# A change to a kernel

A Trainium2 kernel in raw Bass. Each change is traced through the code before it is run; then its result is given, and at the end why.

## The inputs

From the reference program:

~~~python
D_MODEL = 2048
BATCH = 1
SEQ = 256
DEPTH = 1
N_ATTN_HEADS = 8
HEAD_DIM = 128
D_ATTN = N_ATTN_HEADS * HEAD_DIM
D_CONV = D_MODEL - D_ATTN
D_MIX = D_ATTN + D_CONV
D_IN = 3 * D_ATTN + 2 * D_CONV
DILATED_BRANCHES = ((128, 1), (512, 4), (2048, 16))
BLK = 128
CONV_WIDTH = 31
D_FF = ((-(-8 * D_MODEL // 3) + 255) // 256) * 256
D_PLE = 256
EPS = 1e-6
kernel_name = "hymba_dilated_attn_conformer_conv_hybrid"
_drawn_inputs = setup_inputs
def setup_inputs(seed: int = 0) -> dict:
    key = jax.random.key(seed)
    ks = jax.random.split(key, 20)
    def nrm(k, shape, scale):
        return jax.random.normal(k, shape, jnp.float32) * scale
    def gain(k, n):
        return 1.0 + 0.02 * jax.random.normal(k, (DEPTH, n), jnp.float32)
    return {
        "x": nrm(ks[0], (BATCH, SEQ, D_MODEL), 1.0),
        "p": nrm(ks[1], (DEPTH, BATCH, SEQ, D_PLE), 1.0),
        "g_mix": gain(ks[2], D_MODEL),
        "w_in": nrm(ks[3], (DEPTH, D_MODEL, D_IN), D_MODEL ** -0.5),
        "w_dw": nrm(ks[4], (DEPTH, CONV_WIDTH, 1, D_CONV), CONV_WIDTH ** -0.5),
        "b_dw": nrm(ks[5], (DEPTH, D_CONV), 0.02),
        "g_conv_ln": gain(ks[6], D_CONV),
        "b_conv_ln": nrm(ks[7], (DEPTH, D_CONV), 0.02),
        "w_out": nrm(ks[8], (DEPTH, D_MIX, D_MODEL), D_MIX ** -0.5),
        "g_ffn": gain(ks[9], D_MODEL),
        "w_gate": nrm(ks[10], (DEPTH, D_MODEL, D_FF), D_MODEL ** -0.5),
        "w_up": nrm(ks[11], (DEPTH, D_MODEL, D_FF), D_MODEL ** -0.5),
        "w_down": nrm(ks[12], (DEPTH, D_FF, D_MODEL), D_FF ** -0.5),
        "g_ple": gain(ks[13], D_MODEL),
        "w_pgate": nrm(ks[14], (DEPTH, D_MODEL, D_MODEL), D_MODEL ** -0.5),
        "b_pgate": nrm(ks[15], (DEPTH, D_MODEL), 0.02),
        "w_ple": nrm(ks[16], (DEPTH, D_PLE, D_MODEL), D_PLE ** -0.5),
        "g_final": 1.0 + 0.02 * jax.random.normal(ks[17], (D_MODEL,), jnp.float32),
    }
def setup_inputs(seed=0):
    import zlib
    import numpy as np
    out = dict(_drawn_inputs(seed))
    spreads = {}
    factors = {'g_mix': 5.547,
     'b_dw': 10.19,
     'g_conv_ln': 18.975,
     'b_conv_ln': 19.963,
     'g_ffn': 4.358,
     'g_ple': 64.0,
     'b_pgate': 64.0,
     'g_final': 8.0}
    for name, (base, spread) in spreads.items():
        noise = np.random.default_rng([zlib.crc32(name.encode()), seed]).standard_normal(out[name].shape)
        drawn = base * np.exp(spread * noise) if base else spread * noise
        out[name] = __import__('jax').numpy.asarray(drawn.astype(out[name].dtype))
    for name, factor in factors.items():
        out[name] = (out[name] * factor).astype(out[name].dtype)
    return out
~~~

## The kernel

This version passes the check below. Parts that the changes do not touch are left out, as marked.

~~~python
import concourse.bass as bass
from concourse import mybir
from contextlib import ExitStack
F32 = mybir.dt.float32
F32R = mybir.dt.float32r
I32 = mybir.dt.int32
ALU = mybir.AluOpType
ACT = mybir.ActivationFunctionType
AX = mybir.AxisListType
P = 128
T = 256
TT = T // P
D = 2048
KC = D // P
NP = 512
HEADS, DH = 8, 128
D_ATTN = HEADS * DH
D_CONV = D - D_ATTN
CC = D_CONV // P
TAPS = 31
PAD = TAPS - 1
D_FF = 5632
FP = D_FF // NP
D_PLE = 256
EPS = 1e-6
SCALE = float(DH) ** -0.5
NEG = -1e30
IN0 = 0
# ... lines 29 to 37 stand in the diff
PLE0 = LOOP0 + PER_LOOP * LOOPS
DOWN0 = PLE0 + 4
PG0 = DOWN0 + 8
END = PG0 + 32
# ... lines 42 to 63 stand in the diff
    out_rows = out[0].rearrange("(t p) d -> p t d", p=P)
    p_rows = p[0, 0].rearrange("(t p) d -> p t d", p=P)
    def by_rows(w):
# ... lines 67 to 69 left out
    with ExitStack() as ctx:
        def sb(name, shape, dt=F32):
            return ctx.enter_context(nc.sbuf_tensor(name, shape, dt))
        def sem(name):
            return ctx.enter_context(nc.semaphore(name))
        w_raw = sb("w_raw", [P, RAW, 4, NP])
        w_hi = sb("w_hi", [P, SLOTS, 2, NP], F32R)
        w_lo = sb("w_lo", [P, SLOTS, 2, NP], F32R)
        nT_hi = sb("nT_hi", [P, KC, T], F32R)
        nT_lo = sb("nT_lo", [P, KC, T], F32R)
        oT_hi = sb("oT_hi", [P, KC, T], F32R)
        oT_lo = sb("oT_lo", [P, KC, T], F32R)
# ... lines 82 to 85 left out
        mean_w = sb("mean_w", [P, P])
# ... lines 87 to 92 left out
        sq = sb("sq", [P, 4, TT, 4])
        msq = sb("msq", [P, 5, TT])
        rstd = sb("rstd", [P, 5, TT])
        power = sb("power", [P, TT])
# ... lines 97 to 110 left out
        conv = part(6384, CC, T)
# ... lines 112 to 119 left out
        p_raw = part(6384, TT, D_PLE)
        taps_raw = part(6896, D_CONV)
        par_raw = part(7920, P)
        swish = part(0, TT, NP)
        act = part(1024, TT, NP)
        gate_p = part(0, TT, NP)
        pw = part(2048, TT, D)
        b_rows = part(6144, D)
        gf_rows = part(8192, D)
# ... lines 129 to 140 stand in the diff
        consts_ready, ident_ready, pad_ready, dist_ready = sem("consts_ready"), sem("ident_ready"), sem("pad_ready"), sem("dist_ready")
        par_turned, par_ready = sem("par_turned"), sem("par_ready")
        small_turned, taps_ready, pleT_hi_ready, pleT_ready = sem("small_turned"), sem("taps_ready"), sem("pleT_hi_ready"), sem("pleT_ready")
        mask_step = sem("mask_step")
        hT_done, nT_hi_ready, nT_ready = sem("hT_done"), sem("nT_hi_ready"), sem("nT_ready")
        sq_ready, sum_ready, msq_ready, rstd_ready = sem("sq_ready"), sem("sum_ready"), sem("msq_ready"), sem("rstd_ready")
        rb_spread, rb_ready = sem("rb_spread"), sem("rb_ready")
        gate_c_ready, u_ready = sem("gate_c_ready"), sem("u_ready")
        conv_step = sem("conv_step")
        mean_ready, centered, dev_squared, var_ready = sem("mean_ready"), sem("centered"), sem("dev_squared"), sem("var_ready")
        ln_spread, ln_scaled, ln_silu, convT_hi_ready, convT_ready = sem("ln_spread"), sem("ln_scaled"), sem("ln_silu"), sem("convT_hi_ready"), sem("convT_ready")
        scores_ready, masked_ready, ntop_ready, exp_ready = sem("scores_ready"), sem("masked_ready"), sem("ntop_ready"), sem("exp_ready")
        den_ready, rden_ready, prob_ready = sem("den_ready"), sem("rden_ready"), sem("prob_ready")
        probT_turned, probT_ready, o_done, oT_hi_ready, oT_ready = sem("probT_turned"), sem("probT_ready"), sem("o_done"), sem("oT_hi_ready"), sem("oT_ready")
# ... lines 155 to 189 stand in the diff
                        n += 1
            for w in (w_gate_v, w_up_v):
                for k in range(4):
                    load(n, w[:, 4 * k:4 * k + 4, 0:NP])
                    n += 1
            sp.wait_ge(convT_ready, 2)
            sp.wait_ge(oT_ready, HEADS)
            sp.dma_start(b_rows, b_pgate[0].partition_broadcast(P)).then_inc(rows_loaded, 16)
# ... lines 198 to 205 left out
            for c in range(2):
                load(n, w_ple_v[:, :, 2 * c * NP:2 * (c + 1) * NP],
                     dst=w_raw[:, n % RAW].rearrange("p (k f) n -> p k (f n)", f=2))
                n += 1
            for c in range(4):
                load(n, w_down_v[:, 4 * LOOPS:4 * LOOPS + 4, c * NP:(c + 1) * NP])
                n += 1
            for c in range(4):
                for k in range(4):
# ... lines 215 to 224 stand in the diff
            nc.gpsimd.memset(mean_w[:, :], 1.0 / D_CONV).then_inc(consts_ready, 1)
            nc.gpsimd.memset(power[:, :], -0.5).then_inc(consts_ready, 1)
            pool.wait_ge(ident_ready, 1)
            nc.gpsimd.affine_select(out=ident[:, :], in_=ident[:, :], compare_op=ALU.not_equal, fill=1.0,
                                    base=0, pattern=[[-1, P]], channel_multiplier=1).then_inc(ident_ready, 1)
# ... lines 230 to 253 stand in the diff
            for c in range(3):
                pool.wait_ge(sq_ready, 8 * 3 + 2 * (c + 1))
# ... lines 256 to 273 stand in the diff
                                         accum_out=sq[:, norm, t, c:c + 1]).then_inc(sq_ready, 1)
                    squares[0] += 1
            def gain_hi(norm, g_at, c, banks):
                sc.wait_ge(hT_done, 4 * norm + c + 1)
# ... lines 278 to 281 left out
            def exps(hd):
                sc.wait_ge(ntop_ready, hd + 1)
                if hd >= 2:
                    sc.wait_ge(probT_turned, hd - 1)
                for lo, hi, t in ((0, P, 0), (P, 384, 1)):
# ... lines 287 to 303 stand in the diff
                for g in range(2):
                    if m == 16 * (g + 1):
                        sc.wait_ge(panel_read, 2 * g + 2)
# ... lines 307 to 323 left out
                if m == SPREAD_AT + 1:
                    for c in range(CC):
                        if c % 2 == 0:
                            sc.wait_ge(ln_scaled, c // 2 + 1)
                        nc.scalar.activation(conv[:, c], conv[:, c], ACT.Silu, scale=par[:, G_LN + c:G_LN + c + 1],
                                             bias=par[:, B_LN + c:B_LN + c + 1]).then_inc(ln_silu, 1)
                if m == SPREAD_AT + 2:
                    for i in range(2):
                        sc.wait_ge(ln_silu, 4 * i + 4)
# ... lines 333 to 342 stand in the diff
                for t in range(TT):
                    ins = nc.scalar.activation(swish[:, t], LOW[0][t][:, :], ACT.Silu, scale=rstd[:, 1, t:t + 1])
                ins.then_inc(swish_ready, 1)
            def act_hi(j):
                sc.wait_ge(actT_turned, j + 1)
# ... lines 348 to 355 stand in the diff
                step(m)
                if m == FFN0 + 8:
                    sc.wait_ge(rstd_ready, 3)
                    swish_of(m)
                split_hi(m + AHEAD)
            with sc.Fori(0, LOOPS) as it:
                for t in range(PER_LOOP):
                    if t == 2:
                        act_hi(it)
                    if t == 8:
                        sc.wait_ge(act_ready, it + 1)
                        swish_of(LOOP0 + 8 + PER_LOOP * it)
                    split_hi(LOOP0 + t + AHEAD, it)
            for m in range(PLE0, END):
                if m == PLE0 + 2:
                    act_hi(LOOPS)
                if m in (PLE0 + 2, PLE0 + 4):
# ... lines 373 to 379 stand in the diff
                        sc.wait_ge(panel_read, Q_DOWN_LAST + c + 1)
                        sum_squares(2, c)
                    if m == DOWN0 + 4 + 2 * c:
                        gain_hi(2, G_PLE, c, LOW[0])
                for c in range(3):
                    if m == PG0 + 8 * (c + 1):
                        sigmoid_gate(c)
# ... lines 387 to 409 stand in the diff
                    ins = nc.vector.scalar_tensor_tensor(
                        nT_lo[:, 4 * c + k], banks[k // 2][:, (k % 2) * T:(k % 2 + 1) * T],
                        par[:, g_at + 4 * c + k:g_at + 4 * c + k + 1], nT_hi[:, 4 * c + k].bitcast(F32),
                        ALU.mult, ALU.subtract)
                ins.then_inc(nT_ready, 1)
            def mean_square(norm, order):
                ve.wait_ge(sq_ready, 8 * (norm + 1))
                nc.vector.reduce_sum(msq[:, norm], sq[:, norm], axis=AX.X).then_inc(sum_ready, 1)
                ve.wait_ge(sum_ready, norm + 1)
                nc.vector.tensor_scalar(msq[:, norm], msq[:, norm], 1.0 / D, EPS, ALU.mult, ALU.add).then_inc(msq_ready, 1)
            def along_tokens(n):
                return rb[:, :].unsqueeze(1).broadcast_to([P, n, T])
            def add_panel(q, c, done, it=0):
                ve.wait_ge(half_done, done + PER_LOOP * it)
                for t in range(TT):
                    cols = slice(c * NP, (c + 1) * NP)
# ... lines 426 to 474 left out
            def normalise(hd):
                ve.wait_ge(exp_ready, hd + 1)
                for lo, hi, t in ((0, P, 0), (P, 384, 1)):
                    ins = nc.vector.tensor_tensor_reduce(
                        out=prob[:, hd % 2, lo:hi], in0=prob[:, hd % 2, lo:hi], in1=count[:, lo:hi],
                        scale=1.0, scalar=0.0, op0=ALU.mult, op1=ALU.add, accum_out=den[:, hd, t:t + 1])
# ... lines 481 to 488 left out
            def take_panel(q):
# ... lines 490 to 498 left out
                for b in range(2):
                    bank = pair_of(q)[b]
                    if kind == "v":
                        ins = nc.vector.tensor_scalar(v_sb[:, b, g * NP:(g + 1) * NP], bank[:, :], rstd[:, 0, b:b + 1], None, ALU.mult)
                    else:
                        dst = {"q": qT[:, 2 * b:2 * b + 2], "k": kT[:, 2 * b:2 * b + 2], "cg": gate_c[:, 2 * b:2 * b + 2],
                               "cv": u[:, 4 * g + 2 * b:4 * g + 2 * b + 2, PAD:PAD + T]}[kind]
                        ins = nc.vector.tensor_tensor(dst, bank[:, :].rearrange("p (c t) -> p c t", c=2), along_tokens(2), ALU.mult)
                ins.then_inc(panel_read, 1)
            ve.wait_ge(par_turned, 1)
# ... lines 509 to 524 stand in the diff
                if m == 7:
                    mean_square(0, 0)
                mask_steps(m)
                if m == 9:
                    ve.wait_ge(rb_spread, 1)
                    nc.vector.tensor_copy(rb[:, :], ps[6][:, 0:T]).then_inc(rb_ready, 1)
# ... lines 531 to 534 left out
                for g in range(2):
                    if m == 16 * (g + 1) + 1:
                        ve.wait_ge(gate_c_ready, g + 1)
                        ve.wait_ge(panel_read, 2 * g + 2)
                        nc.vector.tensor_tensor(u[:, 4 * g:4 * g + 4, PAD:PAD + T], u[:, 4 * g:4 * g + 4, PAD:PAD + T],
                                                gate_c[:, :, :], ALU.mult).then_inc(u_ready, 1)
                conv_ops(m)
                for hd in range(HEADS):
                    if m == SCORES_AT[hd]:
                        row_max(hd)
                    if m == SCORES_AT[hd] + 1:
                        normalise(hd)
                    if m == VALUES_AT[hd]:
# ... lines 548 to 581 stand in the diff
                        nc.vector.tensor_tensor(oT_lo[:, HEADS + 4 * i:HEADS + 4 * i + 4], conv[:, 4 * i:4 * i + 4],
                                                oT_hi[:, HEADS + 4 * i:HEADS + 4 * i + 4].bitcast(F32), ALU.subtract).then_inc(convT_ready, 1)
            def swiglu(j, done):
                ve.wait_ge(half_done, done)
# ... lines 586 to 588 left out
                ins.then_inc(act_ready, 1)
            def act_lo(j):
                ve.wait_ge(actT_hi_ready, j + 1)
                for i in range(2):
                    ins = nc.vector.tensor_tensor(oT_lo[:, 2 * i:2 * i + 2], HIGH[0][i][:, :].rearrange("p (k t) -> p k t", k=2),
                                                  oT_hi[:, 2 * i:2 * i + 2].bitcast(F32), ALU.subtract)
# ... lines 595 to 601 stand in the diff
                for t in range(PER_LOOP):
                    if t == 2:
                        act_lo(it)
# ... lines 605 to 607 left out
                    if t in (18, 20, 22):
                        c = (t - 18) // 2
                        ve.wait_ge(panel_read, Q_DOWN + c - 3 + 4 * it)
                        add_panel(Q_DOWN + c, c, LOOP0 + t, it)
# ... lines 612 to 635 stand in the diff
            for m in range(PLE0, END):
                if m == PLE0 + 2:
                    act_lo(LOOPS)
                for c in range(4):
                    if m == DOWN0 + 2 * (c + 1):
                        ve.wait_ge(panel_read, Q_DOWN_LAST + c - 3)
                        add_panel(Q_DOWN_LAST + c, c, m)
                    if m == DOWN0 + 4 + 2 * c:
                        gain_lo(2, G_PLE, c, LOW[0])
                if m == DOWN0 + 11:
# ... lines 646 to 673 stand in the diff
                for k in range(2):
                    for t in range(TT):
                        rows = slice(t * P, (t + 1) * P)
                        start, stop = first and k == 0, last and k == 1
# ... lines 678 to 681 left out
            def columns_by_tokens(m, banks, x_hi, x_lo, first, last):
                arrived(m)
                s = m % SLOTS
                for k in range(2):
                    for c in range(4):
                        dst = banks[c // 2][:, (c % 2) * T:(c % 2 + 1) * T]
                        cols = slice(c * P, (c + 1) * P)
# ... lines 689 to 693 left out
            def turn(src, c, banks):
                for k in range(4):
                    for t in range(TT):
                        at = (k % 2) * T + t * P
# ... lines 698 to 701 left out
            def scores(hd):
# ... lines 703 to 706 left out
                bank = ps[4 + hd % 2]
# ... lines 708 to 716 left out
            def values(hd):
                g, b = hd // 4, hd % 4
                pe.wait_ge(panel_read, (7, 10)[g])
# ... lines 720 to 729 stand in the diff
                nc.tensor.matmul(ps[7][:, P:T], v_sb[:, 1, cols], probT[:, b, 2 * P:3 * P], start=False, stop=True).then_inc(o_done, 1)
            def spread(norm, bank, at):
                for t in range(TT):
                    ins = nc.tensor.matmul(bank[:, at + t * P:at + (t + 1) * P], rstd[:, norm, t:t + 1].broadcast_to([P, P]),
                                           ident[:, :], start=True, stop=True)
                return ins
            def before(m):
                if m in (0, 1, 3, 5):
                    c = (m + 1) // 2
                    pe.wait_ge(x_loaded[c], 16)
# ... lines 740 to 746 stand in the diff
                        nc.tensor.transpose(ps[2][:, c * 32:c * 32 + TAPS], taps_raw[0:TAPS, c * P:(c + 1) * P], ident[0:TAPS, 0:TAPS])
                    for k in range(2):
                        for t in range(TT):
                            at = k * T + t * P
# ... lines 751 to 762 left out
                for hd in range(HEADS):
                    if m == SCORES_AT[hd]:
                        scores(hd)
                    if m == TURN_AT[hd]:
                        turn_probs(hd)
                    if m == VALUES_AT[hd]:
# ... lines 769 to 791 stand in the diff
                    pe.wait_ge(convT_ready, 2)
# ... lines 793 to 800 stand in the diff
                        pe.wait_ge(nT_ready, 4 + c + 1)
            def turn_last(c):
                pe.wait_ge(panel_read, Q_DOWN_LAST + c + 1)
# ... lines 804 to 810 stand in the diff
                pe.wait_ge(panel_read, Q_DOWN - 1 + 4 * j)
                turn(act, 0, HIGH[0]).then_inc(actT_turned, 1)
            pe.wait_ge(ident_ready, 2)
            pe.wait_ge(par_loaded, 16 * 6)
            nc.tensor.transpose(ps[3][:, 0:N_PAR], par_raw[0:N_PAR, :], ident[0:N_PAR, 0:N_PAR]).then_inc(par_turned, 1)
            for m in range(IN0, WO_A):
                before(m)
                q, k = m // 8, m % 8
                if k == 0 and q >= 2:
                    pe.wait_ge(panel_read, q - 1)
# ... lines 821 to 827 stand in the diff
                        before(m)
                        if k == 0:
                            pe.wait_ge(panel_read, q0 + c - 1)
                        rows = slice(k0 + 2 * k, k0 + 2 * k + 2)
                        tokens_by_columns(m, pair_of(q0 + c), oT_hi[:, rows], oT_lo[:, rows], k == 0, k == halves - 1)
            for m in range(FFN0, LOOP0):
# ... lines 834 to 837 left out
                rows = slice(2 * k, 2 * k + 2)
                tokens_by_columns(m, LOW[(m - FFN0) // 8], nT_hi[:, rows], nT_lo[:, rows], k == 0, k == 7)
            with pe.Fori(0, LOOPS) as it:
                pe.wait_ge(swish_ready, it + 1)
                for k in range(8):
                    if k == 2:
                        turn_act(it)
                    rows = slice(2 * k, 2 * k + 2)
                    tokens_by_columns(LOOP0 + k, LOW[0], nT_hi[:, rows], nT_lo[:, rows], k == 0, k == 7, it)
                pe.wait_ge(act_ready, it + 1)
                for k in range(8):
                    rows = slice(2 * k, 2 * k + 2)
                    tokens_by_columns(LOOP0 + 8 + k, LOW[1], nT_hi[:, rows], nT_lo[:, rows], k == 0, k == 7, it)
                pe.wait_ge(actT_ready, it + 1)
                for c in range(4):
                    pe.wait_ge(panel_read, Q_DOWN + c - 1 + 4 * it)
                    for k in range(2):
                        rows = slice(2 * k, 2 * k + 2)
                        tokens_by_columns(LOOP0 + 16 + 2 * c + k, pair_of(Q_DOWN + c), oT_hi[:, rows], oT_lo[:, rows], k == 0, k == 1, it)
# ... lines 857 to 873 stand in the diff
                    ins.then_inc(half_done, 1)
# ... lines 875 to 886 stand in the diff
                    pe.wait_ge(gate_in, 2 * (c - 1))
                for k in range(8):
                    if c == 0 and k in (0, 2):
                        turn_last(2 + k // 2)
                    if c == 0 and k % 2 == 0:
# ... lines 892 to 897 stand in the diff
    import numpy as np
    import concourse.bacc as bacc
# ... lines 900 to 910 left out
~~~

## The check

Each version is built for the chip and then run in the instruction-level simulator with its race detector on. The run must end, and the outputs must be finite and agree with the reference within bounds. A version can fail by a data race, a semaphore race, a deadlock, NaN or inf, wrong values, a read of memory that it has not written, or a refusal by the build. The simulator fills memory that was never written with NaN and refuses most reads of bytes that still belong to an earlier tile. The race detector takes semaphore waits and drains, with what follows from them, as order. Queue order serves between TensorE's matmuls and transposes, except in the row-tile case below; on another engine it does not order a compute instruction's write after an earlier compute instruction's read, whatever the distance. It also counts as data races, when nothing orders them, two engines on one PSUM bank and 32-partition quadrant, reads included; two matmuls from different row tiles of one tiling mode into one bank and quadrant; and two Pool instructions in which different Q7 cores both read or both write the same 16 partitions, the cores being counted from each operand's start partition. A wait on an engine's compute instruction covers its earlier compute instructions. Most reads of SBUF or PSUM bytes last written under another tensor's name are refused, padding included.

## Change 1, to the kernel above

~~~diff
--- before.py
+++ after.py
@@ -29,9 +29,9 @@
 IN_PANELS = ["cv0", "cg0", "cv1", "cg1", "q0", "k0", "v0", "q1", "k1", "v1"]
 IN_COLUMN = {"q": 0, "k": D_ATTN, "v": 2 * D_ATTN, "cv": 3 * D_ATTN, "cg": 3 * D_ATTN + D_CONV}
 WO_A = IN0 + 8 * len(IN_PANELS)
-WO_C = WO_A + 8
-WO_B = WO_C + 16
-FFN0 = WO_B + 8
+WO_B = WO_A + 8
+WO_C = WO_B + 8
+FFN0 = WO_C + 16
 LOOP0 = FFN0 + 16
 LOOPS = FP - 1
 PER_LOOP = 24
@@ -42,22 +42,30 @@
 RAW = 4
 SLOTS = 4
 AHEAD = SLOTS
-POOL_UNTIL = FFN0
-Q_WO_A, Q_WO_C, Q_WO_B = 10, 14, 18
+LAST = END - 8
+POOL_UNTIL = WO_C
+Q_WO_A, Q_WO_B, Q_WO_C = 10, 14, 18
 Q_DOWN = 22
 Q_DOWN_LAST = Q_DOWN + 4 * LOOPS
 Q_PG = Q_DOWN_LAST + 4
 SCORES_AT = {h: (49 + 2 * h if h < 4 else 73 + 2 * (h - 4)) for h in range(HEADS)}
 TURN_AT = {h: SCORES_AT[h] + 3 for h in range(HEADS)}
-VALUES_AT = {h: (58 + 2 * h if h < 4 else 82 + 2 * (h - 4)) for h in range(HEADS)}
-CONV_STEPS = [(17, 47), (47, 77)]
+VALUES_AT = {h: (58 + 2 * h if h < 4 else 82 + h - 4) for h in range(HEADS)}
+CONV_STEPS = [(17, 51), (51, 85)]
 CONV_OPS = 4 * TAPS
-MEAN_AT, VAR_AT, SPREAD_AT = 78, 81, 83
+MEAN_AT, VAR_AT, SPREAD_AT = 86, 89, 91
 G_MIX, G_FFN, G_PLE, B_DW, G_LN, B_LN, N_PAR = 0, 16, 32, 48, 56, 64, 72
+def by_pool(m):
+    return m < POOL_UNTIL and m % 4 == 3
 def lo_count(m, it=0):
-    if m < POOL_UNTIL:
-        return (m // 2 + 1, None) if m % 2 == 0 else (None, m // 2 + 1)
-    return POOL_UNTIL // 2 + m - POOL_UNTIL + 1 + PER_LOOP * it, None
+    if by_pool(m):
+        return m // 4 + 1
+    return m + 1 - min(m + 1, POOL_UNTIL) // 4 + PER_LOOP * it
+def splits_at(m):
+    ahead = {LAST - 4: (0, 1), LAST - 3: (2, 3), LAST - 2: (4, 5), LAST - 1: (6,), LAST: (7,)}
+    if m >= LAST - AHEAD:
+        return [LAST + i for i in ahead.get(m, ())]
+    return [m + AHEAD]
 def hybrid_decoder_layer(nc, x, p, g_mix, w_in, w_dw, b_dw, g_conv_ln, b_conv_ln, w_out, g_ffn,
                          w_gate, w_up, w_down, g_ple, w_pgate, b_pgate, w_ple, g_final, out):
     x_rows = x[0].rearrange("(t p) d -> p t d", p=P)
@@ -129,12 +137,26 @@
         ps = [ctx.enter_context(nc.psum_tensor(f"ps{i}", [P, NP], F32)) for i in range(8)]
         LOW = [(ps[0], ps[1]), (ps[2], ps[3])]
         HIGH = [(ps[4], ps[5]), (ps[6], ps[7])]
+        PLE_BANKS = [LOW[0], HIGH[1], LOW[1], LOW[0]]
         def pair_of(q):
             return LOW[q % 2] if q < Q_DOWN else HIGH[q % 2]
+        spare_hi = oT_hi[:, :, :].rearrange("p (s k a) t -> p s k (a t)", k=2, a=2)
+        spare_lo = oT_lo[:, :, :].rearrange("p (s k a) t -> p s k (a t)", k=2, a=2)
+        def slot_of(m):
+            if LAST <= m < LAST + 4:
+                return spare_hi[:, m - LAST], spare_lo[:, m - LAST]
+            return w_hi[:, m % SLOTS], w_lo[:, m % SLOTS]
+        def slot_free(engine, m, it=0):
+            if LAST <= m < LAST + 4:
+                engine.wait_ge(half_done, PG0)
+            elif m >= LAST + 4:
+                engine.wait_ge(half_done, m - 2 * SLOTS + 1)
+            elif m >= SLOTS:
+                engine.wait_ge(half_done, m - SLOTS + 1 + PER_LOOP * it)
         raw_ready = [sem(f"raw_ready{i}") for i in range(RAW)]
         x_loaded = [sem(f"x_loaded{i}") for i in range(4)]
         par_loaded, small_loaded, rows_loaded = sem("par_loaded"), sem("small_loaded"), sem("rows_loaded")
-        out_stored = [sem("out_stored0"), sem("out_stored1")]
+        out_stored = [sem(f"out_stored{i}") for i in range(2 * TT)]
         hi_ready, lo_ready, lo_ready_pool = sem("hi_ready"), sem("lo_ready"), sem("lo_ready_pool")
         half_done = sem("half_done")
         panel_read = sem("panel_read")
@@ -155,35 +177,29 @@
         h_ready = sem("h_ready")
         swish_ready, act_ready, actT_turned, actT_hi_ready, actT_ready = sem("swish_ready"), sem("act_ready"), sem("actT_turned"), sem("actT_hi_ready"), sem("actT_ready")
         pw_ready, gate_in, gate_p_ready, gated = sem("pw_ready"), sem("gate_in"), sem("gate_p_ready"), sem("gated")
-        hg_ready, y_ready = sem("hg_ready"), [sem("y_ready0"), sem("y_ready1")]
+        hg_ready, y_left_ready, y_right_ready, last_done = sem("hg_ready"), sem("y_left_ready"), sem("y_right_ready"), sem("last_done")
         block = ctx.enter_context(nc.Block())
         @block.sync
         def _(sp):
             def load(n, src, it=0, dst=None):
                 if n >= RAW:
                     last = 2 * (n - RAW) + 1
-                    if last < POOL_UNTIL:
-                        sp.wait_ge(lo_ready, lo_count(last - 1)[0])
-                        sp.wait_ge(lo_ready_pool, lo_count(last)[1])
+                    if by_pool(last):
+                        sp.wait_ge(lo_ready, lo_count(last - 1))
+                        sp.wait_ge(lo_ready_pool, lo_count(last))
                     else:
-                        sp.wait_ge(lo_ready, lo_count(last, it)[0])
+                        sp.wait_ge(lo_ready, lo_count(last, it))
                 sp.dma_start(w_raw[:, n % RAW] if dst is None else dst, src).then_inc(raw_ready[n % RAW], 16)
-            for at, v, rows in ((G_MIX, g_mix, KC), (G_FFN, g_ffn, KC), (G_PLE, g_ple, KC),
-                                (B_DW, b_dw, CC), (G_LN, g_conv_ln, CC), (B_LN, b_conv_ln, CC)):
-                sp.dma_start(par_raw[at:at + rows, :], v[0].rearrange("(r c) -> r c", c=P)).then_inc(par_loaded, 16)
             n = 0
             for panel in IN_PANELS:
                 column = IN_COLUMN[panel[:-1]] + NP * int(panel[-1])
                 for k in range(4):
-                    if n == 1:
-                        sp.dma_start(taps_raw[0:TAPS, :], w_dw[0, :, 0, :]).then_inc(small_loaded, 16)
-                        sp.dma_start(p_raw[:, :, :], p_rows).then_inc(small_loaded, 16)
                     if n < 4:
                         cols = slice(n * NP, (n + 1) * NP)
                         sp.dma_start(h[:, :, cols], x_rows[:, :, cols]).then_inc(x_loaded[n], 16)
                     load(n, w_in_v[:, 4 * k:4 * k + 4, column:column + NP])
                     n += 1
-            for blocks in ((0,), (2, 3), (1,)):
+            for blocks in ((0,), (1,), (2, 3)):
                 for c in range(4):
                     for k in blocks:
                         load(n, w_out_v[:, 4 * k:4 * k + 4, c * NP:(c + 1) * NP])
@@ -215,10 +231,11 @@
                     load(n, w_pgate_v[:, 4 * k:4 * k + 4, c * NP:(c + 1) * NP])
                     n += 1
             for t in range(TT):
-                sp.wait_ge(y_ready[t], 1)
-                sp.dma_start(out_rows[:, t], h[:, t]).then_inc(out_stored[t], 16)
-            for t in range(TT):
-                sp.wait_ge(out_stored[t], 16)
+                for i, (ready, cols) in enumerate(((y_left_ready, slice(0, D // 2)), (y_right_ready, slice(D // 2, D)))):
+                    sp.wait_ge(ready, t + 1)
+                    sp.dma_start(out_rows[:, t, cols], h[:, t, cols]).then_inc(out_stored[2 * t + i], 16)
+            for stored in out_stored:
+                sp.wait_ge(stored, 16)
         @block.gpsimd
         def _(pool):
             nc.gpsimd.memset(ident[:, :], 0.0).then_inc(ident_ready, 1)
@@ -230,24 +247,22 @@
             nc.gpsimd.iota(dist[:, 0:P], pattern=[[-1, P]], base=0, channel_multiplier=1).then_inc(dist_ready, 1)
             nc.gpsimd.iota(dist[:, P:384], pattern=[[-1, T]], base=P, channel_multiplier=1).then_inc(dist_ready, 1)
             nc.gpsimd.memset(u[:, :, 0:PAD], 0.0).then_inc(pad_ready, 1)
-            def root(norm, order):
+            def root(norm, order, tiles=slice(0, TT)):
                 if order == 0:
                     pool.wait_ge(consts_ready, 2)
                 pool.wait_ge(msq_ready, order + 1)
-                nc.gpsimd.tensor_tensor(rstd[:, norm], msq[:, norm], power[:, :], ALU.pow).then_inc(rstd_ready, 1)
+                nc.gpsimd.tensor_tensor(rstd[:, norm, tiles], msq[:, norm, tiles], power[:, tiles], ALU.pow).then_inc(rstd_ready, 1)
             def split_lo(m):
                 pool.wait_ge(hi_ready, m + 1)
-                if m >= SLOTS:
-                    pool.wait_ge(half_done, m - SLOTS + 1)
+                slot_free(pool, m)
                 rows = slice(2 * (m % 2), 2 * (m % 2) + 2)
                 nc.gpsimd.tensor_tensor(w_lo[:, m % SLOTS], w_raw[:, (m // 2) % RAW, rows],
                                         w_hi[:, m % SLOTS].bitcast(F32), ALU.subtract).then_inc(lo_ready_pool, 1)
-            for m in range(1, POOL_UNTIL, 2):
+            for m in range(3, POOL_UNTIL, 4):
                 if m == AHEAD + 7:
                     root(0, 0)
-                if m == AHEAD + VAR_AT:
-                    root(4, 1)
                 split_lo(m)
+            root(4, 1)
             root(1, 2)
             root(2, 3)
             pool.wait_ge(rows_loaded, 32)
@@ -256,18 +271,18 @@
                 for t in range(TT):
                     cols = slice(c * NP, (c + 1) * NP)
                     nc.gpsimd.tensor_tensor(h[:, t, cols], h[:, t, cols], gf_rows[:, cols], ALU.mult).then_inc(hg_ready, 1)
-            root(3, 4)
+            for t in range(TT):
+                root(3, 4 + t, slice(t, t + 1))
         @block.scalar
         def _(sc):
             def split_hi(m, it=0):
                 sc.wait_ge(raw_ready[(m // 2) % RAW], 16 * (m // 2 // RAW + 1) + 48 * it)
-                if m >= SLOTS:
-                    sc.wait_ge(half_done, m - SLOTS + 1 + PER_LOOP * it)
+                slot_free(sc, m, it)
                 rows = slice(2 * (m % 2), 2 * (m % 2) + 2)
-                nc.scalar.activation(w_hi[:, m % SLOTS], w_raw[:, (m // 2) % RAW, rows], ACT.Copy).then_inc(hi_ready, 1)
+                nc.scalar.activation(slot_of(m)[0], w_raw[:, (m // 2) % RAW, rows], ACT.Copy).then_inc(hi_ready, 1)
             squares = [0]
-            def sum_squares(norm, c):
-                for t in range(TT):
+            def sum_squares(norm, c, tiles=range(TT)):
+                for t in tiles:
                     if squares[0]:
                         sc.wait_ge(sq_ready, squares[0])
                     nc.scalar.activation(junk[:, :], h[:, t, c * NP:(c + 1) * NP], ACT.Square,
@@ -287,17 +302,23 @@
                     ins = nc.scalar.activation(prob[:, hd % 2, lo:hi], masked[:, hd % 2, lo:hi], ACT.Exp,
                                                scale=SCALE, bias=ntop[:, hd, t:t + 1])
                 ins.then_inc(exp_ready, 1)
+            for at, v, rows in ((G_MIX, g_mix, KC), (G_FFN, g_ffn, KC), (G_PLE, g_ple, KC),
+                                (B_DW, b_dw, CC), (G_LN, g_conv_ln, CC), (B_LN, b_conv_ln, CC)):
+                sc.dma_start(par_raw[at:at + rows, :], v[0].rearrange("(r c) -> r c", c=P)).then_inc(par_loaded, 16)
             sc.wait_ge(par_ready, 1)
             gain_hi(0, G_MIX, 0, HIGH[0])
             for m in range(AHEAD):
                 split_hi(m)
+                if m == 0:
+                    sc.dma_start(taps_raw[0:TAPS, :], w_dw[0, :, 0, :]).then_inc(small_loaded, 16)
+                    sc.dma_start(p_raw[:, :, :], p_rows).then_inc(small_loaded, 16)
             def step(m):
                 for c in range(4):
                     if c and m == 2 * c - 1:
                         gain_hi(0, G_MIX, c, HIGH[c % 2])
                     if m == 2 * c:
                         sum_squares(0, c)
-                if m == 4:
+                if m == 6:
                     sc.wait_ge(small_turned, 1)
                     nc.scalar.activation(pleT_hi[:, :, :], ps[3][:, :].rearrange("p (k t) -> p k t", k=2),
                                          ACT.Copy).then_inc(pleT_hi_ready, 1)
@@ -333,10 +354,10 @@
                         nc.scalar.activation(oT_hi[:, HEADS + 4 * i:HEADS + 4 * i + 4], conv[:, 4 * i:4 * i + 4],
                                              ACT.Copy).then_inc(convT_hi_ready, 1)
                 for c in range(4):
-                    if m == WO_B + 3 + 2 * c:
-                        sc.wait_ge(panel_read, Q_WO_B + c + 1)
+                    if m == WO_C + 4 * (c + 1) + 1:
+                        sc.wait_ge(panel_read, Q_WO_C + c + 1)
                         sum_squares(1, c)
-                    if m == WO_B + 4 + 2 * c:
+                    if m == WO_C + 4 * (c + 1) + 2:
                         gain_hi(1, G_FFN, c, HIGH[0])
             def swish_of(done):
                 sc.wait_ge(half_done, done)
@@ -348,8 +369,8 @@
                 for i in range(2):
                     ins = nc.scalar.activation(oT_hi[:, 2 * i:2 * i + 2], HIGH[0][i][:, :].rearrange("p (k t) -> p k t", k=2), ACT.Copy)
                 ins.then_inc(actT_hi_ready, 1)
-            def sigmoid_gate(c):
-                for t in range(TT):
+            def sigmoid_gate(c, tiles=range(TT)):
+                for t in tiles:
                     sc.wait_ge(gate_in, 2 * c + t + 1)
                     nc.scalar.activation(gate_p[:, t], gate_p[:, t], ACT.Sigmoid).then_inc(gate_p_ready, 1)
             for m in range(IN0, LOOP0):
@@ -373,7 +394,7 @@
                     sc.wait_ge(half_done, m)
                     for c in range(m - PLE0 - 2, m - PLE0):
                         for t in range(TT):
-                            ins = nc.scalar.activation(pw[:, t, c * NP:(c + 1) * NP], LOW[c % 2][t][:, :], ACT.Copy)
+                            ins = nc.scalar.activation(pw[:, t, c * NP:(c + 1) * NP], PLE_BANKS[c][t][:, :], ACT.Copy)
                         ins.then_inc(pw_ready, 1)
                 for c in range(4):
                     if m == DOWN0 + 3 + 2 * c:
@@ -387,23 +408,24 @@
                     if m == PG0 + 8 * (c + 1) + 3:
                         sc.wait_ge(h_ready, c + 1)
                         sum_squares(3, c)
-                if m + AHEAD < END:
-                    split_hi(m + AHEAD)
-            sigmoid_gate(3)
-            sc.wait_ge(h_ready, 4)
-            sum_squares(3, 3)
-            sc.wait_ge(rstd_ready, 5)
-            sc.wait_ge(hg_ready, 8)
-            nc.scalar.activation(h[:, 0], h[:, 0], ACT.Identity, scale=rstd[:, 3, 0:1]).then_inc(y_ready[0], 1)
+                for i in splits_at(m):
+                    split_hi(i)
+            for t in range(TT):
+                sigmoid_gate(3, [t])
+                sc.wait_ge(h_ready, 3 + t + 1)
+                sum_squares(3, 3, [t])
+                sc.wait_ge(rstd_ready, 5 + t)
+                sc.wait_ge(hg_ready, 6 + t + 1)
+                cols = slice(D // 2, D)
+                nc.scalar.activation(h[:, t, cols], h[:, t, cols], ACT.Identity, scale=rstd[:, 3, t:t + 1]).then_inc(y_right_ready, 1)
         @block.vector
         def _(ve):
             def split_lo(m, it=0):
                 ve.wait_ge(hi_ready, m + 1 + PER_LOOP * it)
-                if m >= SLOTS:
-                    ve.wait_ge(half_done, m - SLOTS + 1 + PER_LOOP * it)
+                slot_free(ve, m, it)
                 rows = slice(2 * (m % 2), 2 * (m % 2) + 2)
-                nc.vector.tensor_tensor(w_lo[:, m % SLOTS], w_raw[:, (m // 2) % RAW, rows],
-                                        w_hi[:, m % SLOTS].bitcast(F32), ALU.subtract).then_inc(lo_ready, 1)
+                hi, lo = slot_of(m)
+                nc.vector.tensor_tensor(lo, w_raw[:, (m // 2) % RAW, rows], hi.bitcast(F32), ALU.subtract).then_inc(lo_ready, 1)
             def gain_lo(norm, g_at, c, banks):
                 ve.wait_ge(nT_hi_ready, 4 * norm + c + 1)
                 for k in range(4):
@@ -509,16 +531,17 @@
             nc.vector.tensor_copy(par[:, :], ps[3][:, 0:N_PAR]).then_inc(par_ready, 1)
             ve.wait_ge(par_ready, 1)
             gain_lo(0, G_MIX, 0, HIGH[0])
-            for m in range(0, AHEAD, 2):
-                split_lo(m)
+            for m in range(AHEAD):
+                if not by_pool(m):
+                    split_lo(m)
             def step(m):
                 for c in range(1, 4):
                     if m == 2 * c - 1:
                         gain_lo(0, G_MIX, c, HIGH[c % 2])
-                if m == 3:
+                if m == 6:
                     ve.wait_ge(small_turned, 1)
                     nc.vector.tensor_copy(taps[:, :, 0:TAPS], ps[2][:, 0:CC * 32].rearrange("p (c k) -> p c k", k=32)[:, :, 0:TAPS]).then_inc(taps_ready, 1)
-                if m == 4:
+                if m == 7:
                     ve.wait_ge(pleT_hi_ready, 1)
                     nc.vector.tensor_tensor(pleT_lo[:, :, :], ps[3][:, :].rearrange("p (k t) -> p k t", k=2),
                                             pleT_hi[:, :, :].bitcast(F32), ALU.subtract).then_inc(pleT_ready, 1)
@@ -548,34 +571,34 @@
                         ve.wait_ge(oT_hi_ready, hd + 1)
                         nc.vector.tensor_tensor(oT_lo[:, hd], ps[7][:, 0:T], oT_hi[:, hd].bitcast(F32), ALU.subtract).then_inc(oT_ready, 1)
                 ln_steps(m)
-                for q, start, halves in ((Q_WO_A, WO_A, 2), (Q_WO_C, WO_C, 4), (Q_WO_B, WO_B, 2)):
+                for q, start, halves in ((Q_WO_A, WO_A, 2), (Q_WO_B, WO_B, 2), (Q_WO_C, WO_C, 4)):
                     for c in range(4):
                         if m == start + halves * (c + 1):
                             if q > Q_WO_A:
                                 ve.wait_ge(panel_read, q + c - 3)
                             add_panel(q + c, c, m)
                 for c in range(4):
-                    if m == WO_B + 4 + 2 * c:
+                    if m == WO_C + 4 * (c + 1) + 2:
                         gain_lo(1, G_FFN, c, HIGH[0])
-                if m == WO_B + 11:
+                if m == FFN0 + 3:
                     mean_square(1, 2)
             def ln_steps(m):
                 def wide(bank):
-                    return bank[:, T:2 * T].unsqueeze(1).broadcast_to([P, 2, T])
+                    return bank[:, 0:T].unsqueeze(1).broadcast_to([P, 2, T])
                 if m == MEAN_AT:
                     ve.wait_ge(mean_ready, 1)
                     for i in range(4):
                         c = slice(2 * i, 2 * i + 2)
-                        nc.vector.tensor_tensor(conv[:, c], conv[:, c], wide(ps[7]), ALU.subtract).then_inc(centered, 1)
+                        nc.vector.tensor_tensor(conv[:, c], conv[:, c], wide(ps[4]), ALU.subtract).then_inc(centered, 1)
                 if m == VAR_AT:
                     ve.wait_ge(var_ready, 1)
-                    nc.vector.tensor_scalar(msq[:, 4], ps[7][:, T:T + TT], EPS, None, ALU.add).then_inc(msq_ready, 1)
+                    nc.vector.tensor_scalar(msq[:, 4], ps[4][:, 0:TT], EPS, None, ALU.add).then_inc(msq_ready, 1)
                 if m == SPREAD_AT:
                     ve.wait_ge(ln_spread, 1)
                     ve.wait_ge(centered, 4)
                     for i in range(4):
                         c = slice(2 * i, 2 * i + 2)
-                        nc.vector.tensor_tensor(conv[:, c], conv[:, c], wide(ps[7]), ALU.mult).then_inc(ln_scaled, 1)
+                        nc.vector.tensor_tensor(conv[:, c], conv[:, c], wide(ps[4]), ALU.mult).then_inc(ln_scaled, 1)
                 if m == SPREAD_AT + 2:
                     for i in range(2):
                         ve.wait_ge(convT_hi_ready, i + 1)
@@ -595,7 +618,7 @@
                 ins.then_inc(actT_ready, 1)
             for m in range(IN0, LOOP0):
                 step(m)
-                if m + AHEAD >= POOL_UNTIL or m % 2 == 0:
+                if not by_pool(m + AHEAD):
                     split_lo(m + AHEAD)
             swiglu(0, LOOP0)
             with ve.Fori(0, LOOPS) as it:
@@ -612,24 +635,21 @@
                     split_lo(LOOP0 + t + AHEAD, it)
                 ve.wait_ge(panel_read, Q_DOWN + 4 * it)
                 add_panel(Q_DOWN + 3, 3, LOOP0 + PER_LOOP, it)
-            def gate_input(c):
-                ve.wait_ge(half_done, PG0 + 8 * (c + 1))
+            def gate_input(c, tiles=range(TT)):
                 if c:
                     ve.wait_ge(h_ready, c)
                 else:
                     ve.wait_ge(rows_loaded, 32)
                     ve.wait_ge(rstd_ready, 4)
+                for t in tiles:
+                    nc.vector.scalar_tensor_tensor(gate_p[:, t], pair_of(Q_PG + c)[t][:, :], rstd[:, 2, t:t + 1],
+                                                   b_rows[:, c * NP:(c + 1) * NP], ALU.mult, ALU.add).then_inc(gate_in, 1)
+            def gated_input(c, tiles=range(TT)):
                 cols = slice(c * NP, (c + 1) * NP)
-                for t in range(TT):
-                    ins = nc.vector.scalar_tensor_tensor(gate_p[:, t], pair_of(Q_PG + c)[t][:, :], rstd[:, 2, t:t + 1],
-                                                         b_rows[:, cols], ALU.mult, ALU.add)
-                    ins.then_inc(gate_in, 1)
-            def gated_input(c):
-                cols = slice(c * NP, (c + 1) * NP)
-                for t in range(TT):
+                for t in tiles:
                     ve.wait_ge(gate_p_ready, 2 * c + t + 1)
                     nc.vector.tensor_tensor(gate_p[:, t], gate_p[:, t], pw[:, t, cols], ALU.mult).then_inc(gated, 1)
-                for t in range(TT):
+                for t in tiles:
                     ve.wait_ge(gated, 2 * c + t + 1)
                     ins = nc.vector.tensor_tensor(h[:, t, cols], h[:, t, cols], gate_p[:, t], ALU.add)
                 ins.then_inc(h_ready, 1)
@@ -646,28 +666,30 @@
                     mean_square(2, 3)
                 for c in range(3):
                     if m == PG0 + 8 * (c + 1):
+                        ve.wait_ge(half_done, m)
                         gate_input(c)
                     if m == PG0 + 8 * (c + 1) + 1:
                         gated_input(c)
-                if m + AHEAD < END:
-                    split_lo(m + AHEAD)
-            gate_input(3)
-            gated_input(3)
-            mean_square(3, 4)
-            cols = slice(3 * NP, 4 * NP)
+                for i in splits_at(m):
+                    split_lo(i)
             for t in range(TT):
+                ve.wait_ge(last_done, t + 1)
+                gate_input(3, [t])
+                gated_input(3, [t])
+                ve.wait_ge(sq_ready, 8 * 3 + 6 + t + 1)
+                nc.vector.reduce_sum(msq[:, 3, t:t + 1], sq[:, 3, t], axis=AX.X).then_inc(sum_ready, 1)
+                ve.wait_ge(sum_ready, 3 + t + 1)
+                nc.vector.tensor_scalar(msq[:, 3, t:t + 1], msq[:, 3, t:t + 1], 1.0 / D, EPS, ALU.mult, ALU.add).then_inc(msq_ready, 1)
+                cols = slice(3 * NP, 4 * NP)
                 nc.vector.tensor_tensor(h[:, t, cols], h[:, t, cols], gf_rows[:, cols], ALU.mult).then_inc(hg_ready, 1)
-            ve.wait_ge(rstd_ready, 5)
-            ve.wait_ge(hg_ready, 8)
-            nc.vector.tensor_scalar(h[:, 1], h[:, 1], rstd[:, 3, 1:2], None, ALU.mult).then_inc(y_ready[1], 1)
+                ve.wait_ge(rstd_ready, 5 + t)
+                ve.wait_ge(hg_ready, 6 + t + 1)
+                cols = slice(0, D // 2)
+                nc.vector.tensor_scalar(h[:, t, cols], h[:, t, cols], rstd[:, 3, t:t + 1], None, ALU.mult).then_inc(y_left_ready, 1)
         @block.tensor
         def _(pe):
             def arrived(m, it=0):
-                by_vector, by_pool = lo_count(m, it)
-                if by_pool is None:
-                    pe.wait_ge(lo_ready, by_vector)
-                else:
-                    pe.wait_ge(lo_ready_pool, by_pool)
+                pe.wait_ge(lo_ready_pool if by_pool(m) else lo_ready, lo_count(m, it))
             def tokens_by_columns(m, banks, x_hi, x_lo, first, last, it=0):
                 arrived(m, it)
                 s = m % SLOTS
@@ -720,10 +742,6 @@
                 pe.wait_ge(probT_ready, hd + 1)
                 if hd:
                     pe.wait_ge(oT_ready, hd)
-                if hd == 4:
-                    pe.wait_ge(msq_ready, 2)
-                if hd == 5:
-                    pe.wait_ge(ln_scaled, 4)
                 cols = slice(hd * DH, (hd + 1) * DH)
                 nc.tensor.matmul(ps[7][:, 0:P], v_sb[:, 0, cols], probT[:, b, 0:P], start=True, stop=True)
                 nc.tensor.matmul(ps[7][:, P:T], v_sb[:, 0, cols], probT[:, b, P:2 * P], start=True, stop=False)
@@ -740,7 +758,7 @@
                     if c >= 2:
                         pe.wait_ge(nT_ready, c - 1)
                     turn_h(0, c, HIGH[c % 2])
-                if m == 3:
+                if m == 6:
                     pe.wait_ge(small_loaded, 32)
                     pe.wait_ge(par_ready, 1)
                     for c in range(CC):
@@ -769,23 +787,22 @@
                         values(hd)
                 if m == MEAN_AT:
                     pe.wait_ge(consts_ready, 1)
-                    pe.wait_ge(oT_ready, 4)
+                    pe.wait_ge(masked_ready, HEADS)
                     for c in range(CC):
                         if c % 4 == 0:
                             pe.wait_ge(conv_step, 2 * CONV_OPS if c else CONV_OPS)
-                        ins = nc.tensor.matmul(ps[7][:, T:2 * T], mean_w[:, :], conv[:, c], start=c == 0, stop=c == CC - 1)
+                        ins = nc.tensor.matmul(ps[4][:, 0:T], mean_w[:, :], conv[:, c], start=c == 0, stop=c == CC - 1)
                     ins.then_inc(mean_ready, 1)
                 if m == VAR_AT:
                     pe.wait_ge(dev_squared, 4)
                     for t in range(TT):
                         for c in range(CC):
-                            ins = nc.tensor.matmul(ps[7][:, T + t:T + t + 1], u[:, c, t * P:(t + 1) * P], mean_w[:, 0:1],
+                            ins = nc.tensor.matmul(ps[4][:, t:t + 1], u[:, c, t * P:(t + 1) * P], mean_w[:, 0:1],
                                                    start=c == 0, stop=c == CC - 1)
                     ins.then_inc(var_ready, 1)
                 if m == SPREAD_AT:
                     pe.wait_ge(rstd_ready, 2)
-                    pe.wait_ge(oT_ready, 5)
-                    spread(4, ps[7], T).then_inc(ln_spread, 1)
+                    spread(4, ps[4], 0).then_inc(ln_spread, 1)
                 if m == WO_A:
                     pe.wait_ge(oT_ready, 4)
                 if m == WO_C:
@@ -793,8 +810,8 @@
                 if m == WO_B:
                     pe.wait_ge(oT_ready, HEADS)
                 for c in range(4):
-                    if m == WO_B + 4 + 2 * c:
-                        pe.wait_ge(panel_read, Q_WO_B + c + 1)
+                    if m == WO_C + 4 * (c + 1) + 2:
+                        pe.wait_ge(panel_read, Q_WO_C + c + 1)
                         pe.wait_ge(nT_ready, 4 + c)
                         turn_h(1, c, HIGH[0])
                     if m == FFN0 + 2 * c:
@@ -804,7 +821,7 @@
                 if c:
                     pe.wait_ge(nT_ready, 8 + c)
                 else:
-                    pe.wait_ge(pw_ready, 3)
+                    pe.wait_ge(pw_ready, 4)
                 turn_h(2, c, LOW[0])
             def turn_act(j):
                 pe.wait_ge(act_ready, j + 1)
@@ -821,7 +838,7 @@
                 product = tokens_by_columns if IN_PANELS[q][0] == "v" else columns_by_tokens
                 rows = slice(2 * k, 2 * k + 2)
                 product(m, pair_of(q), nT_hi[:, rows], nT_lo[:, rows], k == 0, k == 7)
-            for q0, start, halves, k0 in ((Q_WO_A, WO_A, 2, 0), (Q_WO_C, WO_C, 4, HEADS), (Q_WO_B, WO_B, 2, 4)):
+            for q0, start, halves, k0 in ((Q_WO_A, WO_A, 2, 0), (Q_WO_B, WO_B, 2, 4), (Q_WO_C, WO_C, 4, HEADS)):
                 for c in range(4):
                     for k in range(halves):
                         m = start + halves * c + k
@@ -857,17 +874,18 @@
             for c in range(2):
                 if c == 0:
                     pe.wait_ge(swish_ready, FP)
-                    pe.wait_ge(act_ready, FP)
+                    pe.wait_ge(panel_read, Q_DOWN_LAST)
                 else:
                     turn_act(LOOPS)
-                    pe.wait_ge(pw_ready, 2)
                 for k in range(2):
                     m = PLE0 + 2 * c + k
                     arrived(m)
                     for f in range(2):
+                        if c == 1 and k == 0 and f == 1:
+                            pe.wait_ge(pw_ready, 1)
                         for t in range(TT):
                             rows = slice(t * P, (t + 1) * P)
-                            dst = LOW[f][t][:, :]
+                            dst = PLE_BANKS[2 * c + f][t][:, :]
                             nc.tensor.matmul(dst, pleT_hi[:, k, rows], w_hi[:, m % SLOTS, f], start=k == 0, stop=False)
                             nc.tensor.matmul(dst, pleT_hi[:, k, rows], w_lo[:, m % SLOTS, f], start=False, stop=False)
                             ins = nc.tensor.matmul(dst, pleT_lo[:, k, rows], w_hi[:, m % SLOTS, f], start=False, stop=k == 1)
@@ -875,12 +893,14 @@
             pe.wait_ge(actT_ready, FP)
             for c in range(4):
                 pe.wait_ge(panel_read, Q_DOWN_LAST + c - 1)
+                if c == 1:
+                    pe.wait_ge(pw_ready, 2)
                 for k in range(2):
                     if k == 0 and c >= 2:
                         turn_last(c - 2)
                     rows = slice(2 * k, 2 * k + 2)
                     tokens_by_columns(DOWN0 + 2 * c + k, pair_of(Q_DOWN_LAST + c), oT_hi[:, rows], oT_lo[:, rows], k == 0, k == 1)
-            for c in range(4):
+            for c in range(3):
                 if c < 2:
                     pe.wait_ge(panel_read, Q_PG + c - 1)
                 else:
@@ -892,6 +912,19 @@
                         pe.wait_ge(nT_ready, 8 + k // 2 + 1)
                     rows = slice(2 * k, 2 * k + 2)
                     tokens_by_columns(PG0 + 8 * c + k, pair_of(Q_PG + c), nT_hi[:, rows], nT_lo[:, rows], k == 0, k == 7)
+            pe.wait_ge(gate_in, 4)
+            for t in range(TT):
+                for m in range(LAST, END):
+                    if t == 0:
+                        arrived(m)
+                    hi, lo = slot_of(m)
+                    for k in range(2):
+                        row = 2 * (m - LAST) + k
+                        dst, tok = pair_of(Q_PG + 3)[t][:, :], slice(t * P, (t + 1) * P)
+                        nc.tensor.matmul(dst, nT_hi[:, row, tok], hi[:, k], start=row == 0, stop=False)
+                        nc.tensor.matmul(dst, nT_hi[:, row, tok], lo[:, k], start=False, stop=False)
+                        ins = nc.tensor.matmul(dst, nT_lo[:, row, tok], hi[:, k], start=False, stop=row == KC - 1)
+                ins.then_inc(last_done, 1)
 _INS = ["x", "p", "g_mix", "w_in", "w_dw", "b_dw", "g_conv_ln", "b_conv_ln", "w_out", "g_ffn",
         "w_gate", "w_up", "w_down", "g_ple", "w_pgate", "b_pgate", "w_ple", "g_final"]
 def kernel(**inputs):
~~~

### Trace

1. Hunks in order.
- Constants: WO_B now precedes WO_C. POOL_UNTIL, VALUES_AT, CONV_STEPS, MEAN/VAR/SPREAD_AT, by_pool, lo_count and splits_at change.
- Tensors: PLE_BANKS, spare views of oT_hi/oT_lo, slot_of, slot_free, four out_stored semaphores.
- Sync: load waits; par, taps and p loads leave this queue; output in four pieces.
- Pool: splits every fourth half; `root(4, 1)` moves behind the loop; root takes tiles.
- Scalar: DMAs issued here, pleT at m = 6, norm 1 squares on WO_C, PLE_BANKS, tail per token tile.
- Vector: splits for halves not taken by Pool, taps and pleT later, layer norm on ps[4], tail per tile.
- Tensor: `arrived`, values waits dropped, LN statistics on ps[4][:, 0:T], WO order, PLE banks, last panel by tile with last_done.

2. Numbers. IN0 = 0 and there are ten panels, so WO_A = 80, WO_B = 88, WO_C = 96, FFN0 = 112, LOOP0 = 128. D_FF/NP = 11, LOOPS = 10, PLE0 = 368, DOWN0 = 372, PG0 = 380, END = 412, LAST = 404. POOL_UNTIL = 96. MEAN_AT = 86, VAR_AT = 89, SPREAD_AT = 91.

3. Do lo_count and the increments agree? Vector takes 0, 1, 2, 4, 5, 6, 8: lo_count(4) = 5 - 1 = 4, and 4 is the fourth vector split. lo_count(3) = 1, the first Pool one. lo_count(94) = 95 - 23 = 72, lo_count(96) = 97 - 24 = 73. Contiguous. In `load`, last is odd: for last % 4 == 3 both semaphores are waited on, and for last % 4 == 1 both halves belong to Vector, so one wait suffices. Counts agree.

4. Spare slots. Splits of 404 to 407 write oT_hi/oT_lo after `engine.wait_ge(half_done, PG0)`, so halves 0 to 379 are done, and the last readers of oT are 372 to 379. The view is 4 x 2 x 512 = 4096 elements, equal to KC*T. Half 408 reuses slot 0 and waits for half_done 401, the completion of half 400; 411 waits for 404, which half 403 supplies. The last eight halves give no half_done, and no printed wait exceeds 404 in the tail. splits_at yields 404,405 / 406,407 / 408,409 / 410 / 411 in order, so hi_ready counts hold.

5. Tail panel. `pe.wait_ge(gate_in, 4)` covers gate_input(1), the last reader of HIGH[(Q_PG+3)%2]. Each tile's group starts at row 0 and stops at row 15 in its own bank. ACT split 411 at step 404 follows sigmoid_gate(2), whose gate_in 5 needs no half_done above 404. No cycle there.

6. Layer norm on ps[4]. `pe.wait_ge(masked_ready, HEADS)` at m = 86 follows the last scores at m = 79, so the score readers of ps[4] look finished. The turned-probability bank is in left-out lines. The remaining values calls are at 82 to 85 on ps[7], no longer shared with the statistics.

7. Pool's move of `root(4, 1)`. It used to be issued inside the loop at m == AHEAD + VAR_AT = 85. Now the loop is `for m in range(3, POOL_UNTIL, 4)`: first trips 3, 7, 11 (11 == AHEAD + 7, so root(0, 0) is issued there), a middle trip 47, last trips 87, 91, 95. Only afterwards comes `root(4, 1)`. What does trip 95 need? `pool.wait_ge(hi_ready, m + 1)` is 96, and `slot_free(pool, 95)` takes its third branch, half_done >= 95 - 4 + 1 = 92.

8. Who supplies half_done 92? Half_done goes up once per half; `add_panel(q + c, c, m)` waits for m at start + halves*(c + 1), which fits one per half. So 92 means half 91 has finished on TensorE. In the WO_B trip c = 1, k = 1, m = 88 + 2 + 1 = 91, the code calls `before(m)` ahead of tokens_by_columns. Inside, `if m == SPREAD_AT:` is true at 91 and issues `pe.wait_ge(rstd_ready, 2)`.

9. Who supplies rstd_ready 2? Only root increments it: root(0, 0) gives 1, and the next is `root(4, 1)`, behind split_lo(95) in Pool's stream. Pool waits for half_done 92, TensorE waits for rstd_ready 2 in front of half 91, and half_done stands at 91. Each waits for the other.

10. Could hi_ready 96 or another engine break this? ACT split_hi(95) is issued at step 91 and itself waits for half_done 92, so ACT is held too. Vector's splits do not increment rstd_ready or half_done. Was the first root(4) wait itself satisfiable? Vector gives msq_ready 2 at VAR_AT = 89 after var_ready, which TensorE supplies in before(89), so the data would be there; only Pool's position prevents the instruction. The engine sequencers handle waits in stream order, so Pool cannot pass its wait on trip 95.

11. Is TensorE certain to reach 91? Half 90 needs lo_count(90) = 91 - 22 = 69 from Vector, split at step 86 after half_done 87. Half 87 needs Pool trip 87, waiting for half_done 84, and half 91's own Pool split waits for half_done 88. All are met before 91. At step 86 Vector waits for mean_ready, supplied by TensorE's before(86) once the conv steps are complete; CONV_STEPS ends at 85. These close.

12. Remaining places, briefly. PLE_BANKS[1] is HIGH[1]; the new wait `panel_read, Q_DOWN_LAST` covers all earlier add_panel readers. `pw_ready, 1` guards LOW[0] reuse as bank set 3, and `pw_ready, 2` guards HIGH[1] before DOWN c = 1. turn_last waits for pw_ready 4. The taps and pleT turning at m = 6 uses ps[2] and ps[3]; panel 1 opens at m = 8, and the wait before it is in left-out lines, so it is not judged. The par loads from ACT are ordered by par_loaded 96.

13. Weighing. The cycle of steps 7 to 9 is on every schedule: Pool at split_lo(95) against TensorE at before(91). Nothing printed earlier shows a race or bad read. The forecast is a hang midway through the WO_B panels.

Verdict before the run: it deadlocks (chance of passing: 3 in 100).

### Result

The version deadlocked.

~~~text
DeadlockException: Deadlock detected!
simulate(): machine quiescent with 47 timeline(s) still parked — deadlock:
  core 0 I-179: parked on SemWait { wait: SyncWait { sync_type: semaphore, id: 117, ant_name: Some("lo_ready_pool"), wait_mode: sem_ge_imm, wait_value: Some(24), wait_reg: None }, receive_overhead_ns: 0 }
  core 0 I-2347: parked on SemWait { wait: SyncWait { sync_type: semaphore, id: 147, ant_name: Some("ln_spread"), wait_mode: sem_ge_imm, wait_value: Some(1), wait_reg: None }, receive_overhead_ns: 11 }
  core 0 I-441: parked on SemWait { wait: SyncWait { sync_type: semaphore, id: 115, ant_name: Some("hi_ready"), wait_mode: sem_ge_imm, wait_value: Some(96), wait_reg: None }, receive_overhead_ns: 8 }
  core 0 I-5105: parked on SemWait { wait: SyncWait { sync_type: semaphore, id: 137, ant_name: Some("rstd_ready"), wait_mode: sem_ge_imm, wait_value: Some(2), wait_reg: None }, receive_overhead_ns: 29 }
~~~

## Trying a fix

Steps 7 to 9 found this. Pool's wait for hi_ready 96 is trip 95; TensorE's wait for rstd_ready 2 is `before(91)`; ln_spread 1 and lo_ready_pool 24 follow from them. The repair is to issue `root(4, 1)` before `split_lo(95)`, on a trip that exists: AHEAD + SPREAD_AT.

~~~diff
--- before.py
+++ after.py
@@ -262,6 +262,7 @@
                 if m == AHEAD + 7:
                     root(0, 0)
+                if m == AHEAD + SPREAD_AT:
+                    root(4, 1)
                 split_lo(m)
-            root(4, 1)
             root(1, 2)
             root(2, 3)
~~~

Trip 95 now waits first for msq_ready 2, which Vector supplies at step 89 from TensorE's `before(89)`. Neither needs Pool's half 95, and half 91 was split one trip earlier. rstd_ready 2 then frees `before(91)`, and the root order 0, 4, 1, 2, 3 stays. The remaining risk is a fault in WO_C, the PLE banks or the tail, which the hang kept from running; the counts read there agree. Chance of passing: 85 in 100.

The patched version passed the check.

The run confirms that `root(4, 1)` ahead of `split_lo(95)` ends the hang and that nothing later fails the check; the patched version was not run on a chip. The patch cures the fault. It gives up no overlap: half 95's split needs `half_done` 92 anyway, which comes only after this root. The top of trip 91 would serve too, since `msq_ready` 2 does not need Pool's half 91.

## Why change 1 failed

The rule is in the code's semaphores and stream order: an engine cannot pass a wait in its own stream, so an increment must not stand behind a wait that itself depends on that increment. The link from Pool to TensorE runs through ACT, whose `split_hi(95)` is held before it can raise `hi_ready`.

The old kernel was protected by `root(4, 1)` at trip 85, inside its loop and ahead of that trip's split.

The Trainium skill's page "Debugging Trainium Hangs" names an unsatisfiable set of semaphore waits as a usual cause of a hang, so a chip would likely hang too (not run).

The trace in hindsight. Steps 7 to 9 decided it, with step 10 supplying the ACT link. Step 9 is false in "Pool waits for half_done 92": Pool's first wait in trip 95 is `hi_ready` 96, where the message parks it. The wait for `half_done` 92 that holds the cycle is ACT's, in `split_hi(95)`. Step 3's sentence on `last % 4 == 3` holds only below `POOL_UNTIL`: from there every half is Vector's, and `load` waits on `lo_ready` alone. The counts agree all the same.

The result settles that half 91 is blocked on `rstd_ready` 2. The patched version keeps the spare slots, the PLE banks and the ps[4] statistics, so the simulator accepts them. Steps 6 and 12 left the turned-probability bank and the wait before panel 1 to lines left out; those were not judged.

To carry over. When an instruction moves behind a loop on one engine, compute the waits of the loop's last trips and check whether any of them, through other engines, needs the increment that the moved instruction gives.
